# A change to a kernel

A Trainium2 kernel in raw Bass. Each change is traced through the code before it is run; then its result is given, and at the end why.

## The inputs

From the reference program:

~~~python
D_MODEL = 1024
BATCH = 1
SEQ = 1024
DEPTH = 1
GRID_W = 64
CTX_LEN = 256
D_SSD = D_MODEL
SSD_HEADDIM = 64
SSD_HEADS = D_SSD // SSD_HEADDIM
SSD_GROUPS = 4
SSD_HEADS_PER_GROUP = SSD_HEADS // SSD_GROUPS
SSD_STATE = 128
CONV_W = 5
CHUNK = 128
CONV_DIM = D_SSD + 2 * SSD_GROUPS * SSD_STATE
D_FOURIER = D_MODEL // 2
FOURIER_GROUPS = 4
FOURIER_CH = D_FOURIER // FOURIER_GROUPS
D_MIX = D_SSD + D_FOURIER
D_PROJ = D_SSD + CONV_DIM + 2 * SSD_HEADS + D_FOURIER
N_EXPERT_GROUPS = 4
EXPERTS_PER_GROUP = 8
N_EXPERTS = N_EXPERT_GROUPS * EXPERTS_PER_GROUP
TOP_K_INNER = 2
D_EXPERT = D_MODEL // 2
EXPERT_BLOCK = 128
EPS = 1e-6
SSM_WIDTH = D_MODEL // 2
SSM_GROUP_CH = 16
SSM_GROUPS = SSM_WIDTH // SSM_GROUP_CH
SSM_STATE = 64
SGU_WIDTH = D_MODEL // 2
SGU_HEADS = 8
SGU_HEAD_DIM = SGU_WIDTH // SGU_HEADS
SGU_CHUNK = 128
IN_WIDTH = SSM_WIDTH + 2 * SGU_WIDTH
N_GROUPS = 4
N_EXPERTS_2 = N_GROUPS * EXPERTS_PER_GROUP
TOP_K = 2
D_FF_EXPERT = D_MODEL // 2
def setup_inputs(seed=0):
    out = dict(first_inputs(seed))
    for name, value in second_inputs(seed + 1).items():
        if name != "x":
            out[name + "_2"] = value
    return out
def setup_inputs(seed=0):
    import zlib
    import numpy as np
    out = dict(_drawn_inputs(seed))
    spreads = {}
    factors = {}
    for name, (base, spread) in spreads.items():
        noise = np.random.default_rng([zlib.crc32(name.encode()), seed]).standard_normal(out[name].shape)
        drawn = base * np.exp(spread * noise) if base else spread * noise
        out[name] = jnp.asarray(drawn.astype(out[name].dtype))
    for name, factor in factors.items():
        out[name] = (out[name] * factor).astype(out[name].dtype)
    return out
~~~

## The kernel

This version passes the check below. Parts that the changes do not touch are left out, as marked.

~~~python
from contextlib import ExitStack
import concourse.bass as bass
from concourse import mybir
P = 128
D = 1024
SEQ = 1024
T = SEQ // P
J = D // P
N_EXPERTS = 32
SB = 64
PAIR = P + SB
NPAIR = 32
# ... lines 13 to 29 left out
def moe_phase(nc, tag, x_in, mod, norm_w, w_rg, b_rg, w_re, b_re, w_gate, w_up, w_down, final_w, x_out, yrows, pool_dma):
# ... lines 31 to 36 left out
    NE, NG = w_gate.shape[0], w_re.shape[0]
# ... lines 38 to 41 left out
    with ExitStack() as ctx:
        def sb(name, shape, dt=F32):
            return ctx.enter_context(nc.sbuf_tensor(f"{tag}_{name}", shape, dt))
        def sem(name):
            return ctx.enter_context(nc.semaphore(f"{tag}_{name}"))
        X = sb("X", [P, T, D])
        ident = sb("ident", [P, P])
# ... lines 49 to 56 left out
        rstd = sb("rstd", [P, T])
# ... lines 58 to 69 left out
        with ExitStack() as c2:
# ... lines 71 to 74 left out
            RXS = 4
            xs = sb2("xs", [P, RXS, D])
# ... lines 77 to 108 left out
            M2 = sb2("M2", [P, T, NE])
# ... lines 110 to 139 left out
            s_sq = sem("sq")
            s_var = sem("var")
            s_rstd = sem("rstd")
            s_sqrt = sem("sqrt")
            s_xm = sem("xm")
            s_xs = sem("xs")
            s_tr = sem("tr")
# ... lines 147 to 440 left out
        expert_pairs(nc, tag, w_a, w_b, s_wa, s_wb, piece, NE, NF, xr_dram, slot_tok, blk_dram, yrows, ident, s_idx, s_xb, sem, idx_a, idx_b, x_a, x_b, tab, s_tab, mod[5 * D:6 * D])
        with ExitStack() as c2:
# ... lines 443 to 450 left out
            s_sd = sem("sd")
# ... lines 452 to 457 left out
            with nc.Block() as block:
# ... lines 459 to 468 left out
                def _(v):
# ... lines 470 to 475 left out
                    for t in range(T + 1):
# ... lines 477 to 483 left out
                        if t >= 1:
# ... lines 485 to 487 left out
                            v.wait_ge(s_sd, u + 1)
# ... lines 489 to 492 left out
                def _(act):
                    for t in range(T + 1):
                        if t < T:
                            act.wait_ge(s_ga[t % GA], 32 * (t // GA + 1))
                            nc.scalar.activation(ya[:, t, :], ya[:, t, :], ACT.Copy, scale=gate1[:, t:t + 1]).then_inc(s_a, 1)
                        if t >= 1:
# ... lines 499 to 504 left out
                            nc.scalar.activation(rstd[:, u:t], ss[:, u:t], ACT.Sqrt).then_inc(s_sd, 1)
# ... lines 506 to 512 left out
def expert_pairs(nc, tag, w_a, w_b, s_wa, s_wb, piece, NE, NF, xr_dram, slot_tok, blk_dram, yrows, ident, s_idx, s_xb, sem, idx_a, idx_b, x_a, x_b, tab, s_tab, g2):
# ... lines 514 to 739 left out
def mod_phase(nc, rows, w, b, out):
# ... lines 741 to 743 left out
    with ExitStack() as ctx:
# ... lines 745 to 750 left out
        s_c, s_b, s_silu, s_mm, s_row, s_out = (ctx.enter_context(nc.semaphore(f"mod_{k}"))
# ... lines 752 to 793 left out
def mod_tiles(nc, ctx, parts, acc):
# ... lines 795 to 803 left out
    s_z, s_c, s_b, s_silu, s_mm, s_row, s_out = (ctx.enter_context(nc.semaphore(f"mt_{k}"))
# ... lines 805 to 854 left out
H, G, HD, NS, CW = 16, 4, 64, 128, 5
HG = H // G
NC = 256 // P
TT = T + NC
# ... lines 859 to 861 left out
def mixer1_in(nc, x_t, c_t, mod, norm1, w_v, conv_w, conv_b, ssd_norm, dt_bias, a_log, ident, masks, cwb, bT, cT,
# ... lines 863 to 881 left out
    with ExitStack() as ctx:
        def sb(name, shape, dt_=F32):
            return ctx.enter_context(nc.sbuf_tensor(f"xp_{name}", shape, dt_))
        def sem(name):
            return ctx.enter_context(nc.semaphore(f"xp_{name}"))
# ... lines 887 to 895 left out
        ss, rstd = sb("ss", [P, TT]), sb("rstd", [P, TT])
        col = sb("col", [P, 2, 3, J])
        bias, alog = sb("bias", [P, 2 * H]), sb("alog", [P, 2 * H])
# ... lines 899 to 901 left out
        zrow = steps[:, :, :, :].rearrange("p n t h -> p (n t h)")[:, 8 * TT * 2 * H - D:]
        assert 4 * TT * 2 * H >= D
        y_r = yrows.rearrange("(b p) d -> b p d", p=P)
        ZB, ZN = 6, 16 * y_r.shape[0]
# ... lines 906 to 912 stand in the diff
        pt2 = pt[:, :, :].rearrange("p (r a) (b c) -> p r (a b) c", r=2, c=P)
        s_x = [sem(f"x{r}") for r in range(4)]
        s_raw = [sem(f"raw{r}") for r in range(2)]
        s_to = [sem(f"to{r}") for r in range(4)]
# ... lines 917 to 924 stand in the diff
            sem(k) for k in ("db", "de", "da", "dl", "dc", "dv", "at", "ad", "dx"))
        def slot(q):
            return pt[:, q % 4, :]
        with nc.Block() as block:
            @block.gpsimd
            def _(pool):
# ... lines 931 to 933 left out
                for tile, op, sign in ((ident, ALU.is_equal, 1), (LE_, ALU.is_ge, 1), (GT, ALU.is_gt, -1),
                                       (GE, ALU.is_ge, -1), (LT, ALU.is_gt, 1)):
                    nc.gpsimd.affine_select(out=tile[:, :], in_=ONE[:, :], compare_op=op, fill=0.0, base=0,
                                            pattern=[[sign, P]], channel_multiplier=-sign).then_inc(s_mask, 1)
            @block.sync
            def _(sp):
# ... lines 940 to 950 left out
                r0 = 0
                for src in (conv_w.rearrange("k (m p) -> (k m) p", p=P), conv_b.rearrange("(m p) -> m p", p=P),
                            ssd_norm.rearrange("(m p) -> m p", p=P)):
                    sp.dma_start(rows[r0:r0 + src.shape[0], :], src).then_inc(s_cin, 16)
# ... lines 955 to 961 stand in the diff
                            for c, src in enumerate((norm1, mod[k, D:2 * D], mod[k, 0:D])):
                                sp.dma_start(col[:, k, c, :], src.rearrange("(p j) -> p j", j=J)).then_inc(s_par, 16)
                    if t in (1, 2):
                        weights(t - 1)
                sp.dma_start(bias[:, :], dt_bias.rearrange("d h -> (d h)").partition_broadcast(P)).then_inc(s_din, 16)
# ... lines 967 to 981 left out
            def _(pe):
                def tile(t):
                    pe.wait_ge(s_xs, t + 1)
                    if t == 0:
# ... lines 986 to 993 stand in the diff
                    pe.wait_ge(s_lo, n + 1)
                    if n < 2:
                        pe.wait_ge(s_tl, (4, T, TT)[g])
                    if i >= 4:
# ... lines 998 to 1005 left out
                def free(q):
                    if q < 4:
                        pe.wait_ge(s_nev, TT)
                    else:
                        pe.wait_ge(s_te, q - 3)
                def turn(m):
                    pe.wait_ge(s_xc, m + 1)
                    for g, (t0, nt) in enumerate(tgroups):
                        free(3 * m + g)
                        for k in range(nt):
                            a = (t0 + k) * P if t0 < T else C0 + k * P
                            last = nc.tensor.transpose(slot(3 * m + g)[:, k * P:(k + 1) * P], xc[:, m % 2, a:a + P], ident[:, :])
                        last.then_inc(s_tq, 1)
                def steps_turned():
                    pe.wait_ge(s_ev, done[DT])
                    free(Q_DT)
                    for t in range(TT):
                        last = nc.tensor.transpose(slot(Q_DT)[:, t * 2 * H:(t + 1) * 2 * H], dtT[:, t * P:(t + 1) * P],
                                                   ident[0:2 * H, 0:2 * H])
# ... lines 1025 to 1041 left out
                pe.wait_ge(s_mask, 5)
                pe.wait_ge(s_cin, 48)
                nc.tensor.transpose(pt[:, 0, 0:NROW], rows[:, :], ident[0:NROW, 0:NROW]).then_inc(s_ct, 1)
# ... lines 1045 to 1065 left out
            def _(act):
                def high(n):
                    m = columns(n)[1]
                    act.wait_ge(s_raw[n % 2], 16 * (n // 2 + 1))
                    nc.scalar.activation(wh[:, n % 2, :, 0:m], raw[:, n % 2, :, 0:m], ACT.Copy).then_inc(s_hi, 1)
                def drain(n, g):
                    i, (a, w) = at[n, g], PARTS[g]
                    act.wait_ge(s_mm, i + 1)
                    if n < NM:
# ... lines 1075 to 1080 left out
                        nc.scalar.activation(xpad[:, n % 2, o:o + w], acc[:, i % 4, 0:w], ACT.Copy).then_inc(s_ev, 1)
                    elif n == DT:
                        nc.scalar.activation(dtT[:, a:a + w], acc[0:2 * H, i % 4, 0:w], ACT.Copy).then_inc(s_ev, 1)
                    else:
# ... lines 1085 to 1087 left out
                        nc.scalar.activation(ob[:, o % RO, :], acc[:, i % 4, :], ACT.Silu if n < F0 else ACT.Copy).then_inc(s_ev, 1)
# ... lines 1089 to 1091 left out
                def convolved(m):
# ... lines 1093 to 1096 left out
                    if m < NT:
                        nc.scalar.activation(xc[:, m % 2, :], cacc[:, :], ACT.Silu, bias=b).then_inc(s_xc, 1)
                    if 8 <= m < NT:
                        nc.scalar.activation(bT[:, m - 8, :], cacc[:, 0:SEQ], ACT.Silu, bias=b).then_inc(s_ch, 1)
                    if m >= NT:
                        nc.scalar.activation(cT[:, m - NT, :], cacc[:, 0:SEQ], ACT.Silu, bias=b).then_inc(s_xc, 1)
                def step_sizes():
# ... lines 1104 to 1107 left out
                    act.wait_ge(s_zf, ZN)
                    nc.scalar.activation(lg[:, :, :], u[:, :, :], ACT.Ln, bias=1.0).then_inc(s_de, 1)
                def decay_values():
                    act.wait_ge(s_dc, 1)
# ... lines 1112 to 1117 stand in the diff
                        if t > 0:
                            act.wait_ge(s_sq, t)
                        nc.scalar.activation(junk, xin[:, t % 4, :], ACT.Square, accum_out=ss[:, t:t + 1]).then_inc(s_sq, 1)
                    if 0 < t <= TT:
                        v = t - 1
# ... lines 1123 to 1135 stand in the diff
                    drain(n, g)
                    if done[n] == i + 1:
                        if n + 2 < NCH:
                            high(n + 2)
# ... lines 1140 to 1148 left out
            def _(v):
# ... lines 1150 to 1181 left out
                def step_sizes():
                    v.wait_ge(s_din, 32)
                    v.wait_ge(s_tq, Q_DT + 1)
                    nc.vector.tensor_tensor(draw[:, :, :], slot(Q_DT)[:, 0:TT * 2 * H].rearrange("p (t h) -> p t h", h=2 * H),
                                            bc(bias[:, :], TT, 1), ALU.add).then_inc(s_te, 1)
# ... lines 1187 to 1229 left out
                clink = Chain(v, s_col)
                for k in range(2):
                    clink(nc.vector.scalar_tensor_tensor(out=col[:, k, 0, :], in0=col[:, k, 1, :], scalar=1.0,
                                                         in1=col[:, k, 0, :], op0=ALU.add, op1=ALU.mult))
                for t in range(TT + 2):
                    if t < TT:
                        v.wait_ge(s_sq, t + 1)
                        nc.vector.tensor_scalar(ss[:, t:t + 1], ss[:, t:t + 1], 1.0 / D, EPS, ALU.mult, ALU.add).then_inc(s_var, 1)
                        v.wait_ge(s_sd, t + 1)
                        nc.vector.reciprocal(rstd[:, t:t + 1], rstd[:, t:t + 1]).then_inc(s_rstd, 1)
                    if 0 < t <= TT:
# ... lines 1241 to 1247 stand in the diff
                    if t in (3, 4):
                        low(t - 3)
                    if t > 1:
                        b = t - 2
                        v.wait_ge(s_th, b + 1)
                        k = slice(b * P, (b + 1) * P)
                        nc.vector.tensor_tensor(xl[:, :, k], tv[:, b % 2, :, :], xh[:, :, k].bitcast(F32), ALU.subtract).then_inc(s_tl, 1)
                        v.wait_ge(s_tl, b + 1)
# ... lines 1256 to 1268 left out
def ssd_scan(nc, masks, ident, xs_dram, b_dram, bT, cT, eend, etot, acs, lnd, a_dram, d_skip, z_dram, y_dram, ssq):
# ... lines 1270 to 1282 left out
    with ExitStack() as ctx:
# ... lines 1284 to 1287 left out
        def sem(name):
            return ctx.enter_context(nc.semaphore(f"ss_{name}"))
# ... lines 1290 to 1311 left out
        s_in, s_b, s_r, s_e, s_ea, s_sq, s_xe, s_h, s_cbm, s_gm, s_yo, s_y, s_cb, s_o, s_st, s_dg, s_q, s_v, s_qe = (
            sem(k) for k in ("in", "b", "r", "e", "ea", "sq", "xe", "h", "cbm", "gm", "yo", "y", "cb", "o", "st", "dg", "q", "v", "qe"))
# ... lines 1314 to 1316 left out
        with nc.Block() as block:
# ... lines 1318 to 1365 left out
            def _(pe):
# ... lines 1367 to 1405 left out
                def squares(k):
                    n, c = nth[k], jobs[lat[k]][1]
                    pe.wait_ge(s_sq, n + 1)
# ... lines 1409 to 1427 left out
            def _(act):
# ... lines 1429 to 1436 left out
                def states_products(k):
# ... lines 1438 to 1440 left out
                    nc.scalar.activation(cbm[:, :, :], p_cb[:, :, :], ACT.Copy).then_inc(s_cbm, 1)
                def keep(k):
                    act.wait_ge(s_dg, k + 1)
                    nc.scalar.activation(ysb[:, jobs[lat[k]][1], :, :], p_y[:, :, :], ACT.Copy).then_inc(s_y, 1)
                def square(k):
                    n = nth[k]
                    act.wait_ge(s_y, k + 1)
                    nc.scalar.activation(zb[:, n % 2, :, :], yz[:, n % 2, :, :], ACT.Square).then_inc(s_sq, 1)
# ... lines 1449 to 1462 left out
            def _(v):
# ... lines 1464 to 1504 left out
                for k in range(NK):
# ... lines 1506 to 1518 left out
                    if k in nth:
# ... lines 1520 to 1522 left out
                        if n >= 2:
                            v.wait_ge(s_yd[n % 2], 16 * (n // 2))
                            v.wait_ge(s_sq, n - 1)
# ... lines 1526 to 1531 left out
def fourier(nc, f_dram, fh, fl, w_four, dft, rot, mod_parts):
    C = 512
    with ExitStack() as ctx:
# ... lines 1535 to 1538 left out
        def sem(name):
            return ctx.enter_context(nc.semaphore(f"fo_{name}"))
# ... lines 1541 to 1554 left out
        with nc.Block() as block:
# ... lines 1556 to 1595 left out
            def _(act):
                mod_silu(act)
                for t in range(T):
                    act.wait_ge(s_u, t + 1)
                    nc.scalar.activation(ab[:, 0, t, :].rearrange("p (g c) -> p g c", g=G), p_u[:, t % 2, :, 0, :], ACT.Copy).then_inc(s_ev, 1)
                    nc.scalar.activation(ab[:, 1, t, :].rearrange("p (g c) -> p g c", g=G), p_u[:, t % 2, :, 1, :], ACT.Copy,
                                         scale=-1.0).then_inc(s_ev, 1)
                for k2 in range(T):
                    act.wait_ge(s_o, k2 + 1)
                    nc.scalar.activation(fh[:, :, k2::T], p_f[:, k2 % 2, :, :], ACT.Copy).then_inc(s_oe, 1)
# ... lines 1606 to 1657 left out
def split_stream(nc, ctx, tag, units, width, R):
    raw = [ctx.enter_context(nc.sbuf_tensor(f"{tag}_raw{r}", [P, width], F32)) for r in range(R)]
    s_raw = [ctx.enter_context(nc.semaphore(f"{tag}_raw{r}")) for r in range(R)]
    s_hi, s_lo = (ctx.enter_context(nc.semaphore(f"{tag}_{k}")) for k in ("hi", "lo"))
# ... lines 1662 to 1669 left out
    def scalar(act):
        for u, (_, high, _) in enumerate(units):
            act.wait_ge(s_raw[u % R], 16 * (u // R + 1))
            nc.scalar.activation(high, value(u), ACT.Copy).then_inc(s_hi, 1)
# ... lines 1674 to 1678 left out
def mix_out(nc, tag, ph, pl, part, w_parts, x_rows, gate, out_rows, R=2):
    K = ph.shape[1]
    with ExitStack() as ctx:
# ... lines 1682 to 1685 left out
        s_g = ctx.enter_context(nc.semaphore(f"{tag}_sg"))
        s_x = [ctx.enter_context(nc.semaphore(f"{tag}_sx{r}")) for r in range(2)]
        s_mm, s_t, s_y = (ctx.enter_context(nc.semaphore(f"{tag}_{k}")) for k in ("mm", "st", "sy"))
        s_o = [ctx.enter_context(nc.semaphore(f"{tag}_so{r}")) for r in range(2)]
# ... lines 1690 to 1739 left out
def mixer1_out(nc, tag, fh, fl, y_dram, ssq, ncol, w_y, w_f, x_rows, gate, out_rows):
# ... lines 1741 to 1743 left out
    with ExitStack() as ctx:
        def sb(name, shape, dt_=F32):
            return ctx.enter_context(nc.sbuf_tensor(f"{tag}_{name}", shape, dt_))
        def sem(name):
            return ctx.enter_context(nc.semaphore(f"{tag}_{name}"))
# ... lines 1749 to 1756 left out
        s_g, s_sd, s_rs, s_sc, s_hi, s_lo, s_k, s_mm, s_t, s_y = (
            sem(k) for k in ("sg", "sd", "rs", "sc", "hi", "lo", "k", "mm", "st", "sy"))
# ... lines 1759 to 1775 left out
        with nc.Block() as block:
# ... lines 1777 to 1816 left out
            def _(act):
                nc.scalar.activation(ssq[:, :], ssq[:, :], ACT.Sqrt).then_inc(s_sd, 1)
                for u, (what, k, h) in enumerate(units):
                    high, v = split(u)[0], source(u)[1]
                    if what == "w":
                        act.wait_ge(s_raw[u % R], 16 * (u // R + 1))
                        if k < KY:
                            nc.scalar.activation(high, v, ACT.Copy, scale=ncol[:, k:k + 1]).then_inc(s_hi, 1)
                        else:
                            nc.scalar.activation(high, v, ACT.Copy).then_inc(s_hi, 1)
                    else:
# ... lines 1828 to 1830 left out
                        nc.scalar.activation(high, v, ACT.Copy).then_inc(s_hi, 1)
# ... lines 1832 to 1837 left out
            def _(v):
# ... lines 1839 to 1845 left out
                def inverse(h):
                    if h == 0:
                        v.wait_ge(s_sd, 1)
# ... lines 1849 to 1875 left out
def mixer1_phase(nc, x, ctx_in, mod, norm1, w_in, conv_w, conv_b, dt_bias, a_log, d_skip, ssd_norm, w_four, w_out,
# ... lines 1877 to 1885 left out
    with ExitStack() as top:
        ident = top.enter_context(nc.sbuf_tensor("x1_ident", [P, P], F32))
        ssq = top.enter_context(nc.sbuf_tensor("x1_ssq", [P, SEQ], F32))
        cwb = top.enter_context(nc.sbuf_tensor("x1_cwb", [P, (CW + 1) * 16 + J], F32))
        with ExitStack() as mid:
# ... lines 1891 to 1893 left out
            bT, cT = sb("bT", [P, G, SEQ]), sb("cT", [P, G, SEQ])
# ... lines 1895 to 1902 left out
def store(nc, tag, src, dst):
    with nc.semaphore(f"{tag}_s") as s_st:
# ... lines 1905 to 1909 left out
def dft_tables():
# ... lines 1911 to 1913 left out
    scale = 1.0 / np.sqrt(SEQ * P)
# ... lines 1915 to 1923 left out
M2 = W2 // P
# ... lines 1925 to 1931 left out
def merge(nc, ya_dram, yb_dram, gates, w_a, w_b, m_dram):
    with ExitStack() as ctx:
# ... lines 1934 to 1937 left out
        s_g = [ctx.enter_context(nc.semaphore(f"mg_g{r}")) for r in range(4)]
        s_o = [ctx.enter_context(nc.semaphore(f"mg_o{r}")) for r in range(4)]
        s_mm, s_v, s_m = (ctx.enter_context(nc.semaphore(f"mg_{k}")) for k in ("mm", "v", "m"))
# ... lines 1941 to 1950 left out
        split_sync, split_scalar, split_vector, s_lo, _ = split_stream(nc, ctx, "mgs", units, M2 * 512, 3)
        with nc.Block() as block:
# ... lines 1953 to 1961 left out
            def _(pe):
                for i, (m, h) in enumerate(steps):
# ... lines 1964 to 1966 left out
                    for k in range(2):
# ... lines 1968 to 1970 left out
                        for j in range(M2):
                            nc.tensor.matmul(o, wh[:, n, k, j, c], yh[:, k, j, tok], start=(j == 0), stop=False)
                            nc.tensor.matmul(o, wh[:, n, k, j, c], yl[:, k, j, tok], start=False, stop=False)
                            last = nc.tensor.matmul(o, wl[:, n, k, j, c], yh[:, k, j, tok], start=False, stop=(j == M2 - 1))
# ... lines 1975 to 1999 left out
def mixer2_front(nc, h_t, mod, norm1, w_in, w_gate, b_gate, a_re, a_im, b_re, b_im, c_re, c_im, d_skip, log_step,
                 w_glu, b_glu, ln_g, ln_b, sgu_w, sgu_b, ident, ya_dram, yb_dram, gates):
    U0, A0, G0 = M2, 2 * M2, 3 * M2
    L0 = G0 + 2 * D // P
    NCH, NB = L0 + M2, G0 + 2
# ... lines 2005 to 2023 left out
    with ExitStack() as ctx:
        def sb(name, shape, dt_=F32, to=ctx):
            return to.enter_context(nc.sbuf_tensor(f"xq_{name}", shape, dt_))
        def sem(name):
            return ctx.enter_context(nc.semaphore(f"xq_{name}"))
# ... lines 2029 to 2033 left out
        bcol = sb("bcol", [P, 2 * D // P + M2])
# ... lines 2035 to 2041 left out
        pt = ctx.enter_context(nc.psum_tensor("xq_pt", [P, 4, 512], F32))
# ... lines 2043 to 2047 left out
        def rows_of(n):
            return M2 if n >= L0 else J
# ... lines 2050 to 2053 left out
        def high(act, n):
            act.wait_ge(s_raw[n % 2], 16 * (n // 2 + 1))
            k = rows_of(n)
            nc.scalar.activation(wh[:, n % 2, 0:k, :], raw[:, n % 2, 0:k, :], ACT.Copy).then_inc(s_hi, 1)
# ... lines 2058 to 2073 left out
        def gate(act, n, g):
            i, o, m = at[n, g], 2 * (n - G0) + g, n - G0
            act.wait_ge(s_mm, i + 1)
            if o >= RO:
                act.wait_ge(s_o[o % RO], 16 * (o // RO))
            nc.scalar.activation(ob[:, o % RO, :], acc[:, i % 4, :], ACT.Sigmoid, bias=bcol[:, m:m + 1]).then_inc(s_ev, 1)
            act.wait_ge(s_ev, i + 1)
            act.dma_start(gates[m // 8][m % 8][:, g * 512:(g + 1) * 512], ob[:, o % RO, :]).then_inc(s_o[o % RO], 16)
# ... lines 2082 to 2090 stand in the diff
            vv = S[:, 0:4, :].rearrange("p a (b c) -> p (a b) c", c=W2)
            bb, fb = sa("bb", [P, 2, NQ, SC]), sa("fb", [P, 2, NQ, SC])
            rev = sa("rev", [P, 2, TC, NQ])
            vch, uch = sa("vch", [P, M2, SEQ]), sa("uch", [P, M2, SEQ])
# ... lines 2095 to 2097 left out
            bsb = sa("bsb", [P, M2, P])
            tmp = sa("tmp", [P, 2, M2, P])
            stat, ag, sd = sa("stat", [P, T, 6]), sa("ag", [P, T, 2]), sa("sd", [P, T])
            tril, ones = sa("tril", [P, P]), sa("ones", [P, P])
            zero = bsb[:, :, 0:(TC - 1) * SC]
            brow, rows = tmp[0:NR, 1, 0, :], tmp[0:NQ, 0, 0:3, :]
            ls = sa("ls", [NQ, 2])
            ss, rstd, col = sa("ss", [P, T]), sa("rstd", [P, T]), sa("col", [P, 3, J])
            par = sa("par", [P, 3, NQ])
            v_ = {n: sa(n, [P, NQ]) for n in ("lr", "dtv", "m", "th", "k", "r", "ra", "sn", "cs", "den", "nr", "t1", "t2", "fr", "fi")}
            s_x = [sem(f"x{r}") for r in range(NX)]
# ... lines 2109 to 2116 stand in the diff
                sem(k) for k in ("pt", "td", "ta", "ag", "lsd", "ln", "lv", "mx", "yb"))
            Q_W, Q_C, Q_V, Q_X = 0, 2, 3, 3 + T
            pt2 = pt[:, :, :].rearrange("p (r a) (b c) -> p r (a b) c", r=2, c=P)
            def free(pe, q):
                if q < 4:
                    pe.wait_ge(s_nev, T)
# ... lines 2123 to 2128 left out
            with nc.Block() as block:
                @block.gpsimd
                def _(pool):
# ... lines 2132 to 2134 left out
                    for tile, op, sign in ((ident, ALU.is_equal, 1), (tril, ALU.is_ge, -1)):
                        nc.gpsimd.affine_select(out=tile[:, :], in_=ones[:, :], compare_op=op, fill=0.0, base=0,
                                                pattern=[[sign, P]], channel_multiplier=-sign).then_inc(s_mask, 1)
# ... lines 2138 to 2140 left out
                def _(sp):
                    sp.dma_start(xin[:, 0, :], h_t[0]).then_inc(s_x[0], 16)
                    sp.dma_start(ls[:, :], log_step.rearrange("(q r) -> q r", r=2)).then_inc(s_in, 16)
                    sp.dma_start(rows[:, 0, :], a_re.rearrange("(q r) n -> q (r n)", r=2)).then_inc(s_in, 16)
                    sp.dma_start(rows[:, 1, :], a_im.rearrange("(q r) n -> q (r n)", r=2)).then_inc(s_in, 16)
                    sp.dma_start(brow[0:2 * D // P, :], b_gate.rearrange("(m p) -> m p", p=P)).then_inc(s_cin, 16)
                    sp.dma_start(brow[2 * D // P:NR, :], b_glu.rearrange("(m p) -> m p", p=P)).then_inc(s_cin, 16)
                    for c, src in enumerate((norm1, mod[D:2 * D], mod[0:D])):
# ... lines 2149 to 2155 stand in the diff
                    weights(sp, 2)
                    sp.dma_start(ws[:, :, :], sgu_w.rearrange("h t s -> t h s")).then_inc(s_w, 16)
                    sp.dma_start(lg[:, :], ln_g.partition_broadcast(P)).then_inc(s_l, 16)
                    sp.dma_start(lb[:, :], ln_b.partition_broadcast(P)).then_inc(s_l, 16)
                    sp.wait_ge(s_one, 2)
                    sp.dma_start(g_dram.rearrange("j (b a) x -> (j b) a x", a=M2)[:, :, 0:(TC - 1) * SC], zero).then_inc(s_zf, 16)
# ... lines 2162 to 2168 left out
                    sp.wait_ge(s_tl, T)
# ... lines 2170 to 2179 left out
                def _(pe):
                    def tile(t):
                        pe.wait_ge(s_xs, t + 1)
                        if t == 0:
# ... lines 2184 to 2191 stand in the diff
                            pe.wait_ge(s_tl, 4 * (g + 1))
                        product(pe, n, g, xh, xl)
                    def mix_weights():
                        pe.wait_ge(s_wm, 1)
                        for a in range(2):
                            free(pe, Q_W + a)
                            for h in range(4):
                                last = nc.tensor.transpose(slot(Q_W + a)[:, h * P:(h + 1) * P], ws[:, 4 * a + h, :], ident[:, :])
                            last.then_inc(s_pt, 1)
                    def c_turned():
                        pe.wait_ge(s_c, 64)
                        free(pe, Q_C)
                        for k in range(2):
                            for q in range(NQ):
                                last = nc.tensor.transpose(slot(Q_C)[:, (k * NQ + q) * SC:(k * NQ + q + 1) * SC], crow[:, k, q, :],
                                                           ident[0:SC, 0:SC])
                        last.then_inc(s_pt, 1)
                    def v_turned():
                        pe.wait_ge(s_ev, done[U0 - 1])
                        for t in range(T):
                            free(pe, Q_V + t)
                            for m in range(M2):
                                last = nc.tensor.transpose(slot(Q_V + t)[:, m * P:(m + 1) * P], vch[:, m, t * P:(t + 1) * P], ident[:, :])
                            last.then_inc(s_pt, 1)
                    def mixed(c):
                        pe.wait_ge(s_ln, c + 1)
                        free(pe, Q_X + c)
                        for m in range(M2):
# ... lines 2220 to 2224 left out
                    pe.wait_ge(s_mask, 2)
                    pe.wait_ge(s_cin, 32)
                    nc.tensor.transpose(pt[:, 0, 0:NR], brow, ident[0:NR, 0:NR]).then_inc(s_ct, 1)
                    pe.wait_ge(s_ls, 1)
                    for k in range(3):
                        last = nc.tensor.transpose(pt[:, 1, k * NQ:(k + 1) * NQ], rows[:, k, :], ident[0:NQ, 0:NQ])
# ... lines 2231 to 2254 left out
                def _(act):
                    def drain(n, g):
# ... lines 2257 to 2265 left out
                        else:
                            m = n - A0
                            if m >= 2 and g == 0:
                                act.wait_ge(s_z[m % 2], 16)
                            nc.scalar.activation(zob[:, m % 2, :, g * 64:(g + 1) * 64], acc[:, i % 4, :].rearrange("p (c t) -> p t c", t=TC),
                                                 ACT.Copy).then_inc(s_ev, 1)
# ... lines 2272 to 2277 stand in the diff
                            if t > 0:
                                act.wait_ge(s_sq, t)
                            nc.scalar.activation(junk, xin[:, t % NX, :], ACT.Square, accum_out=ss[:, t:t + 1]).then_inc(s_sq, 1)
                        if 0 < t <= T:
                            u = t - 1
# ... lines 2283 to 2295 stand in the diff
                        drain(n, g)
                        if done[n] == i + 1:
                            high(act, n + 2)
                            if n == 0:
# ... lines 2300 to 2306 left out
                            if n == A0 - 1:
                                act.wait_ge(s_cd, 1)
                                for t in range(T):
                                    act.wait_ge(s_pt, Q_V + t + 1)
                                    nc.scalar.activation(vv[:, t, :], slot(Q_V + t), ACT.Copy).then_inc(s_ta, 1)
                            if n == A0:
                                act.wait_ge(s_ag, 1)
                                nc.scalar.activation(sd[:, :], sd[:, :], ACT.Sqrt).then_inc(s_lsd, 1)
                    for r in range(2):
                        act.wait_ge(s_z[r], 16 * (M2 // 2))
                @block.vector
                def _(v):
# ... lines 2319 to 2335 left out
                    def discretized():
# ... lines 2337 to 2342 left out
                        tt(g("th"), li, g("dtv"), ALU.mult)
                        ts(g("k"), g("th"), 1.0 / TWO_PI, ALU.mult)
                        ts(g("k"), g("k"), ROUND, ALU.add)
                        ts(g("k"), g("k"), -ROUND, ALU.add)
                        stt(g("r"), g("k"), -CW1, g("th"), ALU.mult, ALU.add)
# ... lines 2348 to 2406 left out
                    def normalized():
# ... lines 2408 to 2413 left out
                        nc.vector.tensor_scalar(sd[:, :], ag[:, :, 1], LN_EPS, None, ALU.add).then_inc(s_ag, 1)
                        v.wait_ge(s_lsd, 1)
                        ln(nc.vector.reciprocal(sd[:, :], sd[:, :]))
                        v.wait_ge(s_l, 32)
                        for t in range(T):
                            ln(nc.vector.tensor_scalar(vv[:, t, :], vv[:, t, :], ag[:, t, 0:1], sd[:, t:t + 1], ALU.subtract, ALU.mult))
                            ln(nc.vector.tensor_tensor(vv[:, t, :], vv[:, t, :], lg[:, :], ALU.mult))
                            nc.vector.tensor_tensor(vv[:, t, :], vv[:, t, :], lb[:, :], ALU.add).then_inc(s_ln, 1)
                    def gated(c):
# ... lines 2423 to 2426 left out
                        nc.vector.tensor_tensor(tmp[:, c % 2, :, :], slot(Q_X + c).rearrange("p (m t) -> p m t", m=M2), bsb[:, :, :],
# ... lines 2428 to 2433 left out
                    nc.vector.tensor_copy(bcol[:, :], pt[:, 0, 0:NR]).then_inc(s_cw, 1)
# ... lines 2435 to 2439 left out
                    nc.vector.scalar_tensor_tensor(out=col[:, 0, :], in0=col[:, 1, :], scalar=1.0, in1=col[:, 0, :],
                                                   op0=ALU.add, op1=ALU.mult).then_inc(s_col, 1)
                    v.wait_ge(s_col, 1)
                    for t in range(T + 2):
                        if t < T:
                            v.wait_ge(s_sq, t + 1)
                            nc.vector.tensor_scalar(ss[:, t:t + 1], ss[:, t:t + 1], 1.0 / D, EPS, ALU.mult, ALU.add).then_inc(s_var, 1)
                            v.wait_ge(s_sd, t + 1)
                            nc.vector.reciprocal(rstd[:, t:t + 1], rstd[:, t:t + 1]).then_inc(s_rstd, 1)
# ... lines 2449 to 2455 stand in the diff
                        if t > 1:
                            b = t - 2
                            v.wait_ge(s_th, b + 1)
                            k = slice(b * P, (b + 1) * P)
                            nc.vector.tensor_tensor(xl[:, :, k], tv[:, b % 2, :, :], xh[:, :, k].bitcast(F32), ALU.subtract).then_inc(s_tl, 1)
                            v.wait_ge(s_tl, b + 1)
# ... lines 2462 to 2468 left out
        with ExitStack() as st:
# ... lines 2470 to 2475 left out
            yl, yh = sa("yl", [P, M2, SEQ], F32R), sa("yh", [P, M2, SEQ], F32R)
# ... lines 2477 to 2479 left out
            yT = Z[:, 2:4].rearrange("p a q c -> p (a q c)").rearrange("p (m n) -> p m n", m=M2)
# ... lines 2481 to 2488 left out
            s_ys = [sem(f"ys{m}") for m in range(M2)]
            s_yt = [sem(f"yt{m}") for m in range(M2)]
# ... lines 2491 to 2508 left out
            with nc.Block() as block:
# ... lines 2510 to 2514 left out
                def _(sp):
# ... lines 2516 to 2529 left out
                    for m in range(M2):
                        sp.wait_ge(s_ya, 2 * (m + 1))
                        sp.dma_start(ya_dram[:, m, :], yo[:, m % 2, :]).then_inc(s_yo[m % 2], 16)
                    for r in range(2):
                        sp.wait_ge(s_yo[r], 16 * (M2 // 2))
                @block.tensor
                def _(pe):
                    def turned(i):
                        u = ("T", i)
                        free(pe, u)
                        for k in range(4):
                            last = nc.tensor.transpose(slot(qof[u])[:, k * P:(k + 1) * P], (wre, wim)[k % 2][:, 2 * i + k // 2, :, :], ident[:, :])
# ... lines 2542 to 2576 left out
                    for i, (n, g) in enumerate(order[done[NB - 1]:]):
                        if n == L0 and g == 0:
                            pe.wait_ge(s_yl, M2)
                        product(pe, n, g, xh if n < L0 else yh, xl if n < L0 else yl)
                        if i == 0:
                            pe.wait_ge(s_dx, 1)
                            nc.tensor.transpose(slot(0)[:, 0:SG], dexp[:, :, :].rearrange("g t h -> g (t h)"), ident[0:SG, 0:SG]).then_inc(s_pb, 1)
# ... lines 2584 to 2594 left out
                def _(act):
                    def evict_turned(i):
# ... lines 2597 to 2599 left out
                        nc.scalar.activation(bt[:, i % 4, :, :, :], slot(qof["T", i]).rearrange("p (a k n) -> p a k n", a=2, k=2),
                                             ACT.Copy).then_inc(s_ba, 1)
                    def evict_inputs(i):
# ... lines 2603 to 2605 left out
                        nc.scalar.activation(z_im[:, 2 * i:2 * i + 2, :], o[:, :, 1, :], ACT.Copy).then_inc(s_ba, 1)
# ... lines 2607 to 2619 left out
                    def y_high(m):
# ... lines 2621 to 2623 left out
                        nc.scalar.activation(yh[:, m, :], yT[:, m, :], ACT.Copy).then_inc(s_yh, 1)
                    for i, (n, g) in enumerate(order[done[NB - 1]:]):
                        if n < L0:
                            gate(act, n, g)
                        else:
# ... lines 2629 to 2636 left out
                            nc.scalar.activation(ob[:, o % RO, :], acc[:, j % 4, :], ACT.Sigmoid, bias=bcol[:, b:b + 1]).then_inc(s_ev, 1)
# ... lines 2638 to 2645 left out
                        if i == NS2 // 2 + 1:
                            act.wait_ge(s_pb, qof["G", 0] + 1)
                            nc.scalar.activation(gs[:, :], slot(qof["G", 0]), ACT.Copy).then_inc(s_ba, 1)
# ... lines 2649 to 2750 left out
def mixer2_phase(nc, h_in, mod, norm1, w_in, w_gate, b_gate, a_re, a_im, b_re, b_im, c_re, c_im, d_skip, log_step,
# ... lines 2752 to 2757 left out
    with ExitStack() as top:
        with nc.sbuf_tensor("x2_ident", [P, P], F32) as ident:
# ... lines 2760 to 2814 left out
~~~

## The check

Each version is built for the chip and then run in the instruction-level simulator with its race detector on. The run must end, and the outputs must be finite and agree with the reference within bounds. A version can fail by a data race, a semaphore race, a deadlock, NaN or inf, wrong values, a read of memory that it has not written, or a refusal by the build. The simulator fills memory that was never written with NaN and refuses most reads of bytes that still belong to an earlier tile.

## Change 1, to the kernel above

~~~diff
--- before.py
+++ after.py
@@ -906,7 +906,7 @@
         s_zr, s_zf = sem("zr"), sem("zf")
         aT = sb("aT", [3 * H, T, P])
         xin = bT
-        xs, tv = cT[:, 0:2, :], cT[:, 2:4, :].rearrange("p r (j c) -> p r j c", j=J)
+        dgr, tv = cT[:, 0, 0:2 * P].rearrange("p (r c) -> p r c", r=2), cT[:, 2:4, :].rearrange("p r (j c) -> p r j c", j=J)
         junk = ob[:, 0:2, :].rearrange("p a b -> p (a b)")
         pt = ctx.enter_context(nc.psum_tensor("xp_pt", [P, 4, 512], F32))
         acc = ctx.enter_context(nc.psum_tensor("xp_acc", [P, 4, 512], F32))
@@ -917,8 +917,8 @@
         s_o = [sem(f"o{r}") for r in range(RO)]
         s_one, s_mask, s_cin, s_ct, s_cw, s_par, s_col, s_din = (
             sem(k) for k in ("one", "mask", "cin", "ct", "cw", "par", "col", "din"))
-        s_sq, s_var, s_sd, s_rstd, s_xs, s_tr, s_nev, s_th, s_tl = (
-            sem(k) for k in ("sq", "var", "sd", "rstd", "xs", "tr", "nev", "th", "tl"))
+        s_sq, s_var, s_sd, s_rstd, s_xs, s_tr, s_nev, s_nea, s_th, s_tl = (
+            sem(k) for k in ("sq", "var", "sd", "rstd", "xs", "tr", "nev", "nea", "th", "tl"))
         s_hi, s_lo, s_mm, s_ev, s_pad, s_cv, s_ch, s_xc, s_tq, s_te, s_link = (
             sem(k) for k in ("hi", "lo", "mm", "ev", "pad", "cv", "ch", "xc", "tq", "te", "link"))
         s_db, s_de, s_da, s_dl, s_dc, s_dv, s_at, s_ad, s_dx = (
@@ -955,7 +955,7 @@
                     r0 += src.shape[0]
                 for t in range(TT):
                     if t >= 4:
-                        sp.wait_ge(s_xs, t - 3)
+                        sp.wait_ge(s_tr, t - 3)
                     sp.dma_start(xin[:, t % 4, :], x_t[t] if t < T else c_t[t - T]).then_inc(s_x[t % 4], 16)
                     if t == 0:
                         for k in range(2):
@@ -986,8 +986,9 @@
                         pe.wait_ge(s_cw, 1)
                     if t >= 2:
                         pe.wait_ge(s_nev, t - 1)
+                        pe.wait_ge(s_nea, t - 1)
                     for j in range(J):
-                        last = nc.tensor.transpose(pt2[:, t % 2, j, :], xs[:, t % 2, j::J], ident[:, :])
+                        last = nc.tensor.matmul(pt2[:, t % 2, j, :], xin[:, t % 4, j::J], dgr[:, t % 2, :], start=True, stop=True)
                     last.then_inc(s_tr, 1)
                 def product(n, g):
                     i, (a, w), m = at[n, g], PARTS[g], columns(n)[1]
@@ -1112,6 +1113,7 @@
                     nc.scalar.activation(lnd[:, :, :], draw[:, :, :], ACT.Ln).then_inc(s_dx, 1)
                     nc.scalar.activation(eend[:, :, :], eend[:, :, :], ACT.Exp).then_inc(s_dx, 1)
                     nc.scalar.activation(etot[:, :, :], etot[:, :, :], ACT.Exp).then_inc(s_dx, 1)
+                act.wait_ge(s_mask, 1)
                 for t in range(TT + 2):
                     if t < TT:
                         act.wait_ge(s_x[t % 4], 16 * (t // 4 + 1))
@@ -1123,13 +1125,21 @@
                         act.wait_ge(s_rstd, v + 1)
                         if v >= 2:
                             act.wait_ge(s_tr, v - 1)
-                        nc.scalar.activation(xs[:, v % 2, :], xin[:, v % 4, :], ACT.Copy, scale=rstd[:, v:v + 1]).then_inc(s_xs, 1)
+                        nc.scalar.activation(dgr[:, v % 2, :], ident[:, :], ACT.Copy, scale=rstd[:, v:v + 1]).then_inc(s_xs, 1)
                     if t < TT:
                         act.wait_ge(s_var, t + 1)
                         nc.scalar.activation(rstd[:, t:t + 1], ss[:, t:t + 1], ACT.Sqrt).then_inc(s_sd, 1)
                     if t in (2, 3):
                         high(t - 2)
                     if t > 1:
+                        k = int(t - 2 >= T)
+                        if t == 2:
+                            act.wait_ge(s_col, 2)
+                        act.wait_ge(s_tr, t - 1)
+                        for j in range(J // 2, J):
+                            last = nc.scalar.activation(tv[:, t % 2, j, :], pt2[:, t % 2, j, :], ACT.Identity, scale=col[:, k, 0, j:j + 1], bias=col[:, k, 2, j:j + 1])
+                        last.then_inc(s_nea, 1)
+                        act.wait_ge(s_nea, t - 1)
                         act.wait_ge(s_nev, t - 1)
                         nc.scalar.activation(xh[:, :, (t - 2) * P:(t - 1) * P], tv[:, t % 2, :, :], ACT.Copy).then_inc(s_th, 1)
                 for i, (n, g) in enumerate(order):
@@ -1241,7 +1251,7 @@
                         b = t - 1
                         k = int(b >= T)
                         v.wait_ge(s_tr, b + 1)
-                        for j in range(J):
+                        for j in range(J // 2):
                             last = nc.vector.tensor_scalar(tv[:, b % 2, j, :], pt2[:, b % 2, j, :], col[:, k, 0, j:j + 1],
                                                            col[:, k, 2, j:j + 1], ALU.mult, ALU.add)
                         last.then_inc(s_nev, 1)
@@ -2082,9 +2092,9 @@
         with ExitStack() as st:
             def sa(name, shape, dt_=F32):
                 return sb(name, shape, dt_, st)
-            NX, NR = 3, 2 * D // P + M2
+            NX, NR = 4, 2 * D // P + M2
             S = sa("S", [P, 8, D])
-            xin, xs = S[:, 0:3, :], S[:, 3:5, :]
+            xin, dgr = S[:, 0:4, :], S[:, 4, 0:2 * P].rearrange("p (r c) -> p r c", r=2)
             tv, junk = S[:, 5:7, :].rearrange("p r (j c) -> p r j c", j=J), S[:, 7, :]
             w1, w2 = (S[:, 2 * k:2 * k + 2, :].rearrange("p a (b c d) -> p (a b) c d", c=TC, d=SC) for k in range(2))
             crow = S[0:SC, 4:8, :].rearrange("p (k a) (b c) -> p k (a b) c", k=2, c=P)
@@ -2109,8 +2119,8 @@
             s_z = [sem(f"z{r}") for r in range(2)]
             s_one, s_mask, s_zf, s_cin, s_ct, s_cw, s_in, s_ls, s_pp, s_par, s_col = (
                 sem(k) for k in ("one", "mask", "zf", "cin", "ct", "cw", "in", "ls", "pp", "par", "col"))
-            s_sq, s_var, s_sd, s_rstd, s_xs, s_tr, s_nev, s_th, s_tl = (
-                sem(k) for k in ("sq", "var", "sd", "rstd", "xs", "tr", "nev", "th", "tl"))
+            s_sq, s_var, s_sd, s_rstd, s_xs, s_tr, s_nev, s_nea, s_th, s_tl = (
+                sem(k) for k in ("sq", "var", "sd", "rstd", "xs", "tr", "nev", "nea", "th", "tl"))
             s_w, s_l, s_bs, s_b, s_c, s_wm, s_cv, s_ca, s_cx, s_cd = (
                 sem(k) for k in ("w", "l", "bs", "b", "c", "wm", "cv", "ca", "cx", "cd"))
             s_pt, s_td, s_ta, s_ag, s_lsd, s_ln, s_lv, s_mx, s_yb = (
@@ -2149,7 +2159,7 @@
                         sp.dma_start(col[:, c, :], src.rearrange("(p j) -> p j", j=J)).then_inc(s_par, 16)
                     for t in range(1, T):
                         if t >= NX:
-                            sp.wait_ge(s_xs, t - NX + 1)
+                            sp.wait_ge(s_tr, t - NX + 1)
                         sp.dma_start(xin[:, t % NX, :], h_t[t]).then_inc(s_x[t % NX], 16)
                         if t in (1, 2):
                             weights(sp, t - 1)
@@ -2184,8 +2194,9 @@
                             pe.wait_ge(s_cw, 2)
                         if t >= 2:
                             pe.wait_ge(s_nev, t - 1)
+                            pe.wait_ge(s_nea, t - 1)
                         for j in range(J):
-                            last = nc.tensor.transpose(pt2[:, t % 2, j, :], xs[:, t % 2, j::J], ident[:, :])
+                            last = nc.tensor.matmul(pt2[:, t % 2, j, :], xin[:, t % NX, j::J], dgr[:, t % 2, :], start=True, stop=True)
                         last.then_inc(s_tr, 1)
                     def projected(n, g):
                         if n < 2:
@@ -2272,6 +2283,7 @@
                             if g == 1:
                                 act.wait_ge(s_ev, i + 1)
                                 act.dma_start(za_dram[m * P:(m + 1) * P, :, :], zob[:, m % 2, :, :]).then_inc(s_z[m % 2], 16)
+                    act.wait_ge(s_mask, 1)
                     for t in range(T + 2):
                         if t < T:
                             act.wait_ge(s_x[t % NX], 16 * (t // NX + 1))
@@ -2283,13 +2295,20 @@
                             act.wait_ge(s_rstd, u + 1)
                             if u >= 2:
                                 act.wait_ge(s_tr, u - 1)
-                            nc.scalar.activation(xs[:, u % 2, :], xin[:, u % NX, :], ACT.Copy, scale=rstd[:, u:u + 1]).then_inc(s_xs, 1)
+                            nc.scalar.activation(dgr[:, u % 2, :], ident[:, :], ACT.Copy, scale=rstd[:, u:u + 1]).then_inc(s_xs, 1)
                         if t < T:
                             act.wait_ge(s_var, t + 1)
                             nc.scalar.activation(rstd[:, t:t + 1], ss[:, t:t + 1], ACT.Sqrt).then_inc(s_sd, 1)
                         if t in (2, 3):
                             high(act, t - 2)
                         if t > 1:
+                            if t == 2:
+                                act.wait_ge(s_col, 1)
+                            act.wait_ge(s_tr, t - 1)
+                            for j in range(J // 2, J):
+                                last = nc.scalar.activation(tv[:, t % 2, j, :], pt2[:, t % 2, j, :], ACT.Identity, scale=col[:, 0, j:j + 1], bias=col[:, 2, j:j + 1])
+                            last.then_inc(s_nea, 1)
+                            act.wait_ge(s_nea, t - 1)
                             act.wait_ge(s_nev, t - 1)
                             nc.scalar.activation(xh[:, :, (t - 2) * P:(t - 1) * P], tv[:, t % 2, :, :], ACT.Copy).then_inc(s_th, 1)
                     for i, (n, g) in enumerate(order[0:done[NB - 1]]):
@@ -2449,7 +2468,7 @@
                         if 0 < t <= T:
                             b = t - 1
                             v.wait_ge(s_tr, b + 1)
-                            for j in range(J):
+                            for j in range(J // 2):
                                 last = nc.vector.tensor_scalar(tv[:, b % 2, j, :], pt2[:, b % 2, j, :], col[:, 0, j:j + 1],
                                                                col[:, 2, j:j + 1], ALU.mult, ALU.add)
                             last.then_inc(s_nev, 1)
~~~

### Trace

1. Hunks in the diff's order.
   - mixer1_in 906: `xs` (cT rows 0 and 1) goes; `dgr` is a [P, 2, 128] view of cT row 0. `tv` stays on cT rows 2 and 3.
   - 917: new semaphore `s_nea`.
   - 955: the `xin` reload waits on `s_tr` instead of `s_xs`.
   - 986: PE also waits `s_nea`, and `transpose(xs)` becomes `matmul(pt2, xin, dgr)`.
   - 1112: ACT waits `s_mask` 1.
   - 1123: ACT writes `dgr` from `ident` and `rstd`, then evicts j = 4..7 of `pt2` into `tv`.
   - 1241: Vector evicts only j = 0..3.
   - mixer2_front 2082: NX goes 3 to 4, `xin` = S[:, 0:4], `dgr` in S[:, 4]. The hunks at 2109 to 2449 mirror those above, with `s_col` 1.

2. Matmul value. The stationary operand `xin[:, t % 4, j::J]` is [128 tokens, 128 channels] and the moving operand is diag(rstd). lhsT.T @ rhs gives out[c, tok] = x[tok, c] * rstd[tok], which is what the transpose of the scaled tile gave. Each output is 128 fp32 columns and its own group, `start=True, stop=True`. Four groups share a bank on disjoint columns; a later start clears only written bits, as the Trainium skill's page "PSUM — Partial Sum Buffer" states, and none of them accumulates later. The values hold.

3. PSUM banks. `pt2` splits pt's 4 banks into r = 2 halves of 2 banks. For r = 0, j = 0..3 is bank 0 and j = 4..7 is bank 1. Vector reads bank 2r and ACT reads bank 2r+1 in the same window, so they do not share a bank. PE rewrites half t % 2 after `s_nev` ≥ t-1 and `s_nea` ≥ t-1, that is, after both evictions of tile t-2. No conflict inside the loop.

4. Who writes `ident` before ACT reads it? The Pool loop names `ident` first in both phases and each `affine_select` increments `s_mask`. Each core takes its share in order and completion needs all eight cores, so the first increment belongs to `ident`. `act.wait_ge(s_mask, 1)` covers it.

5. `dgr` and `xin` reuse. `dgr[v % 2]` is rewritten after `s_tr` ≥ v-1, so matmuls of tile v-2 are done. `xin` slot t % 4 reloads after `s_tr` ≥ t-3, so tile t-4 is consumed; its Square came earlier through `s_sq`, `s_sd`, `s_rstd`, `s_xs`. In mixer2, with NX = 4, t = 4 waits `s_tr` 1. S[:, 3] is newly used by `xin`; `w2` and `vv` also overlay it. The sync queue's `sp.wait_ge(s_tl, T)` is printed, but the loads after it are left out.

6. Deadlock? Middle trip t = 5 in mixer2. ACT needs x tile 5, whose load needs `s_tr` 2 (tile 1); `dgr` 1 was issued at ACT trip 2. ACT then needs `s_rstd` 5 (Vector trip 4) and `s_var` 6 (Vector trip 5, after the subtract of tile 2 at trip 4, which needs `s_th` 3 from ACT trip 4). Then `s_tr` 4 needs `dgr` 3 from ACT trip 4, and `s_nev` 4 comes from Vector trip 4. Every source lies earlier, so there is no cycle. `s_col` reaches its count before Vector's loop; `Chain`'s body is left out.

7. `tv` has a new writer, ACT. The slot is t % 2 = (t-2) % 2. The previous reader of that slot is Vector's `tensor_tensor(xl[:, :, k], tv[:, b % 2, :, :], ...)` for tile t-4, run at Vector trip t-2. Is ACT ordered behind that read before it writes? Before the write at trip t, ACT waits `s_rstd` (t ≤ T), `s_var` (t < T) and `s_tr` t-1. Its `s_nev` t-1 wait stands after the writes.
   - Mixer2, t = 5: `s_var` 6 is incremented in Vector trip 5, after trip 3's subtract of tile 1 and its `v.wait_ge(s_tl, b + 1)`. Ordered.
   - t = 8 = T: no `s_var` wait, but `s_rstd` 8 comes from Vector trip 7, after trip 6's subtract of tile 4. Ordered.
   - t = 9 = T+1: neither branch runs. ACT waits only `s_tr` 8, then writes tv[:, 1, 4..7] for tile 7. The earlier reader is the subtract of tile 5 (5 % 2 = 1), in Vector trip 7.

8. Does anything ACT or PE has already seen cover that subtract? Vector trip 7 goes: `s_var` 8, `s_rstd` 8, evict tile 6 (`s_nev` 7), then subtract tile 5 (`s_tl` 6). ACT trip 8 saw `s_rstd` 8 and `s_nev` 7, both incremented before the subtract. `s_tr` 8 is PE tile 7, which waited `s_xs` 8, `s_nev` 6 and `s_nea` 6, none later than Vector trip 6. Could PE have picked up `s_tl` 6 from a product ahead of tile 7? `pe.wait_ge(s_tl, 4 * (g + 1))` asks 4 or 8; 8 needs tile 7 itself subtracted, and 4 is too low. Vector's later increments, `s_nev` 8 among them, are awaited by ACT only after its writes. Queue order on Vector is no help, since its next observed event comes too late. This is a write after read with no ordering edge.

9. The same in mixer1_in with TT = 10: at t = 11 ACT writes tv[:, 1, 4..7] for tile 9; the subtract of tile 7 is in Vector trip 9, after `s_nev` 9 and `s_rstd` 10. ACT holds exactly those plus `s_tr` 10. PE's main loop (1045 to 1065) is left out; a product with g = 1 before tile 9 would carry `s_tl` 8. Mixer2 has no such escape.

10. Remaining places. `free` for q < 4 awaits `s_nev` alone, while ACT now reads the odd banks. `turn` follows `s_xc`, and `steps_turned` and `v_turned` follow `s_ev`, all ACT events after its loop. `mix_weights` rests on `s_wm`, whose increment is unseen. ACT's own read of its `tv` half is covered by `act.wait_ge(s_nea, t - 1)`. Identity with [P, 1] scale and bias from PSUM is legal on ScalarE.

11. Weighing. Values, space, operands and liveness look sound. The one fault that follows from printed lines is the last trip's ACT write of `tv` against Vector's subtract two tiles back: the missing edge exists on every schedule, though the bytes may come out right by timing. The forecast is that the race detector reports a data race on `tv`, in mixer1_in or mixer2_front.

Verdict before the run: it fails with a data race (chance of passing: 8 in 100).

### Result

The version failed with a data race.

~~~text
RaceCondition: Single-core race (core 0)
WRITE(x1_cT) without proper synchronization with prior op READ(x1_cT) which is DVE instruction #76, but this WRITE is only synchronized with DVE instructions through #75.
Prior Instruction I-3280 : DVE TensorTensor wait:S[xp_th]>=8 out=[dt.float32r@xp_xl_set+896:[[10240, 128], [1280, 8], [1, 128]]] in=[dt.float32@x1_cT_set+3072:[[4096, 128], [1, 1024]], dt.float32@xp_xh_set+896:[[10240, 128], [1280, 8], [1, 128]]] op=AluOpType.subtract  update:S[xp_tl]++1
Current Instruction I-2800 : ACT Activation wait:S[xp_tr]>=10 out=[dt.float32@x1_cT_set+3584:[[4096, 128], [1, 128]]] in=[dt.float32@xp_pt_set+1536:[[2048, 128], [1, 128]], dt.float32@xp_col_set+44:[[48, 128], [1, 1]], dt.float32@xp_col_set+28:[[48, 128], [1, 1]], 0] func=ActivationFunctionType.Identity 
~~~

## Trying a fix

Steps 7 to 9 found this: I-2800 (`xp_tr`>=10, 3584) is trip 11's `tv[:, 1, 4, :]` write; I-3280 (`xp_th`>=8, 3072) is tile 7's subtract. ACT must await `s_tl` t-3 in both phases; `free` needs `s_nea` beside `s_nev`, for the reads ACT took over.

~~~diff
--- before.py
+++ after.py
@@ -1008,4 +1008,5 @@
                     if q < 4:
                         pe.wait_ge(s_nev, TT)
+                        pe.wait_ge(s_nea, TT)
                     else:
                         pe.wait_ge(s_te, q - 3)
@@ -1136,4 +1137,6 @@
                         if t == 2:
                             act.wait_ge(s_col, 2)
+                        if t >= 4:
+                            act.wait_ge(s_tl, t - 3)
                         act.wait_ge(s_tr, t - 1)
                         for j in range(J // 2, J):
@@ -2131,4 +2134,5 @@
                 if q < 4:
                     pe.wait_ge(s_nev, T)
+                    pe.wait_ge(s_nea, T)
                 elif q - 4 < Q_V:
                     pe.wait_ge(s_td, q - 4 + 1)
@@ -2305,4 +2309,6 @@
                             if t == 2:
                                 act.wait_ge(s_col, 1)
+                            if t >= 4:
+                                act.wait_ge(s_tl, t - 3)
                             act.wait_ge(s_tr, t - 1)
                             for j in range(J // 2, J):
~~~

Tile t-4's subtract raises `s_tl` to t-3, so ACT's write at trip t now follows it, the last trip included. No cycle arises: that subtract stands in Vector trip t-2 and needs only `s_th` t-3 from ACT trip t-2. `free` waits for counts that ACT reaches before its product drains. The remaining risk is a second fault in left-out lines, chiefly in mixer2_front, where S[:, 3] gained a use. Chance of passing: 85 in 100.

The patched version passed the check.

The run confirms the `s_tl` waits, not each hunk alone, and nothing on a chip. The message names only mixer1_in; for mixer2_front the need for the `s_tl` wait rests on step 8, with some of PE's lines left out. The wait adds order only in the last trip: in the earlier trips ACT's wait on `s_var` or `s_rstd` already follows that subtract. The `free` waits add no order in mixer1_in: "`free` needs `s_nea`" is false there, since `turn` and `steps_turned` already follow ACT; for mixer2_front it guesses at `s_wm`'s left-out increment. "needs only `s_th` t-3" is false: Vector trip t-2 also awaits `s_sq`, `s_sd`, `s_tr`, all reachable. S[:, 3] held a row of `xs` before the change, so its use changed from `xs` to `xin`.

## Why change 1 failed

The rule, from the Trainium skill's page "Trainium Architecture — The Big Picture" and the message: engines run independently, and unsynchronised concurrent access to the same memory is a hazard. Before the change Vector alone wrote `tv` in this loop, after its own `v.wait_ge(s_tl, b + 1)`.

The values on a chip can be harmed: between ACT's wait on `s_nev` 9 and the write stand one ACT copy of 1024 elements and a wait on `s_tr` 10, which does not cover the subtract, so the subtract may still be reading.

The trace in hindsight. Step 7 decided it by running the last trip, where both guarded waits drop out, and step 9 gave the reported pair.

One slip in step 8: of `s_xs` 8, `s_nev` 6 and `s_nea` 6 it says "none later than Vector trip 6". `s_xs` 8 follows ACT's wait on `s_rstd` 8, which is Vector trip 7, and `s_nea` 6, from ACT trip 7, follows its wait on `s_var` 8, also Vector trip 7. Both increments still precede the subtract, so the finding stands.

Step 9 left open whether an unseen g = 1 product carried `s_tl` 8; the message settles that nothing did. Step 10 left `s_wm` open; the patched version orders `mix_weights` behind ACT's reads through `free`, so its pass does not show whether `s_wm` alone would do.

To carry over. When part of a buffer's writes moves from the engine that also reads it to another engine, check that each of the new writer's writes is ordered after the reader's completion, by a wait of its own or through other waits. Run the pipeline's drain trips by hand, where guarded waits that ordered the middle trips drop out.
